# A change to a kernel

A Trainium2 kernel in Tile. Each change is traced through the code before it is run; then its result is given, and at the end why.

## The inputs

From the reference program:

~~~python
D_MODEL = 1024
BATCH = 1
SEQ = 1024
DEPTH = 2
GRID_W = 64
CTX_LEN = 256
N_EVEN = (DEPTH + 1) // 2
N_ODD = DEPTH // 2
EPS = 1e-6
CHUNK = 64
HA = 8
DKA = 64
DVA = 64
WA = HA * DVA
HB = 8
PB = 64
D_INNER = HB * PB
N_GROUPS = 2
D_STATE = 128
CONV_W = 5
XBC_DIM = D_INNER + 2 * N_GROUPS * D_STATE
REC_SPLITS = (HA * DKA, HA * DKA, HA * DKA, WA, WA, D_INNER, D_INNER, N_GROUPS * D_STATE, N_GROUPS * D_STATE, HB, HB)
IN_COLS = 3 * HA * DKA + 2 * WA + 2 * D_INNER + 2 * N_GROUPS * D_STATE + 2 * HB
H_C = 8
NOPE = 128
ROPE = 64
VH = 128
Q_LORA = 384
KV_LORA = 256
ROPE_THETA = 10000.0
Q_BLOCK = 128
ATTN_SCALE = 1.0 / math.sqrt(NOPE + ROPE)
N_EXPERTS = 16
EXPERT_FF = 1024
CAP_FACTOR = 2
kernel_name = 'hybrid_hgrn2_ssd_mla_ecmoe_diffusion'
~~~

The reference program's inputs, by name, type and shape:

~~~text
x: float32 [1, 1024, 1024]
c: float32 [1, 1024]
ctx: float32 [1, 256, 1024]
c_ctx: float32 [1024]
w_mod: float32 [2, 1024, 6144]
b_mod: float32 [2, 6144]
norm_mix: float32 [2, 1024]
norm_ffn: float32 [2, 1024]
norm_out: float32 [1024]
w_in: float32 [1, 1024, 4112]
w_out_rec: float32 [1, 1024, 1024]
conv_w: float32 [1, 5, 1024]
conv_b: float32 [1, 1024]
lb_gamma: float32 [2, 2, 512]
dt_bias: float32 [1, 2, 8]
a_log: float32 [1, 2, 8]
d_skip: float32 [1, 8]
hgrn_norm: float32 [1, 512]
mamba_norm: float32 [1, 512]
w_dq: float32 [1, 1024, 384]
q_norm: float32 [1, 384]
w_uq: float32 [1, 384, 1536]
w_dkv: float32 [1, 1024, 256]
kv_norm: float32 [1, 256]
w_ukv: float32 [1, 256, 2048]
w_kr: float32 [1, 1024, 64]
w_o: float32 [1, 1024, 1024]
w_router: float32 [2, 1024, 16]
w_gate: float32 [2, 16, 1024, 1024]
w_up: float32 [2, 16, 1024, 1024]
w_down: float32 [2, 16, 1024, 1024]
~~~

## The kernel

This version passes the check below. Parts that the changes do not touch are left out, as marked.

~~~python
import math
from contextlib import ExitStack
import numpy as np
import concourse.bass as bass
import concourse.tile as tile
from concourse import mybir
from concourse.masks import make_identity
F32 = mybir.dt.float32
F32R = mybir.dt.float32r
# ... lines 10 to 15 stand in the diff
PSUM = bass.MemoryType.PSUM
D = 1024
KT = 8
TC = 256
TL = 1024
T = TC + TL
NT = T // 128
EPS = 1e-6
NE = 16
GROUPS = ((0, 256), (256, 512), (768, 512))
class Kernel:
    def __init__(self, tc, io, out, scratch):
        self.tc, self.nc, self.io, self.out = tc, tc.nc, io, out
# ... lines 29 to 31 left out
    def mm3(self, out, a, b, first, last, skip=False):
        mm = self.nc.tensor.matmul
        mm(out, a[0], b[0], start=first, stop=False, skip_group_check=skip)
        mm(out, a[0], b[1], start=False, stop=False, skip_group_check=skip)
        mm(out, a[1], b[0], start=False, stop=last, skip_group_check=skip)
    def split(self, hi, lo, src):
        self.nc.scalar.activation(hi, src, AF.Copy)
        self.nc.vector.tensor_sub(lo, src, hi)
# ... lines 40 to 46 left out
    def constants(self):
        nc, io = self.nc, self.io
        c = self.c = self.ctx.enter_context(self.tc.tile_pool(name="consts", bufs=1))
        self.ident = c.tile([128, 128], F32, name="ident")
# ... lines 51 to 57 stand in the diff
        self.mods = self.scratch("mods", [2, 2, 6 * D])
        jp = c.tile([128, 128], F32, name="jp")
        nc.gpsimd.iota(jp, pattern=[[1, 128]], base=0, channel_multiplier=-1,
# ... lines 61 to 66 left out
    def layer0_constants(self, pool, psum):
        nc, io = self.nc, self.io
# ... lines 69 to 72 left out
        p = psum.tile([128, 512], F32, name="tp", tag="tp")
# ... lines 74 to 84 left out
        self.lb = pool.tile([128, 3, 8], F32, name="lb")
# ... lines 86 to 88 left out
    def ssd_constants(self, pool):
        nc, io = self.nc, self.io
        def mask(name, op):
            m = pool.tile([128, 128], F32, name=name)
            nc.vector.tensor_scalar(m, self.jp, 0.0, None, op0=op)
            return m
        self.le = mask("m_le", OP.is_ge)
        self.ge = mask("m_ge", OP.is_le)
        self.gt = mask("m_gt", OP.is_lt)
        self.lt = mask("m_lt", OP.is_gt)
        self.offd = mask("m_offd", OP.not_equal)
        self.ones = pool.tile([128, 128], F32, name="ones")
        nc.vector.memset(self.ones, 1.0)
        self.dtb = self.row_bcast(pool, "dtb", io["dt_bias"], 16)
        self.alog = self.row_bcast(pool, "alog", io["a_log"], 16)
        self.dsk = self.row_bcast(pool, "dsk", io["d_skip"], 8)
        self.mbn = self.row_bcast(pool, "mbn", io["mamba_norm"], 512)
    def gla_constants(self, pool):
        nc, io = self.nc, self.io
        self.amask = []
        for name, op in (("am_f", OP.is_ge), ("am_b", OP.is_le)):
            m = pool.tile([128, 128], F32, name=name)
            nc.vector.tensor_scalar(m, self.jp, 0.0, None, op0=op)
            nc.vector.memset(m[0:64, 64:128], 0.0)
            nc.vector.memset(m[64:128, 0:64], 0.0)
            for r in (32, 96):
                nc.vector.memset(m[r:r + 32, r - 32:r], 1.0 if op == OP.is_ge else 0.0)
# ... lines 116 to 122 stand in the diff
    def mod_inputs(self, pool, psum):
        nc, io = self.nc, self.io
        cc = pool.tile([48, 128], F32, name="cc")
        nc.sync.dma_start(cc[0:8, :], io["c"].rearrange("b (k p) -> (b k) p", p=128))
        nc.sync.dma_start(cc[8:16, :], io["c_ctx"].rearrange("(k p) -> k p", p=128))
        nc.sync.dma_start(cc[16:32, :], io["norm_mix"].rearrange("l (k p) -> (l k) p", p=128))
        nc.sync.dma_start(cc[32:48, :], io["norm_ffn"].rearrange("l (k p) -> (l k) p", p=128))
        p = psum.tile([128, 512], F32, name="tp", tag="tp")
        nc.tensor.transpose(p[:, :48], cc, self.ident[:48, :48])
        nc.vector.memset(self.sT, 0.0)
# ... lines 133 to 169 stand in the diff
            xs = []
            n = len(tiles)
            ss = pool.tile([128, n], F32, name="ss", bufs=2)
# ... lines 173 to 181 left out
            for k in range(KT):
                p = psum.tile([128, 512], F32, name="tp", tag=ptag, bufs=2)
# ... lines 184 to 188 left out
                nc.vector.tensor_scalar(a[:, :w], p[:, :w], self.G[l][:, i, k:k + 1],
                                        self.modT[l][:, 8 * i + k:8 * i + k + 1], op0=OP.mult, op1=OP.add)
                self.split(ahi[:, k, o], alo[:, k, o], a[:, :w])
    def load_x0(self, x, t):
# ... lines 193 to 232 stand in the diff
        nc.scalar.activation(u, u, AF.Exp, scale=-1.0)
        nc.vector.tensor_scalar(w1, u, 1.0, None, op0=OP.add)
# ... lines 235 to 244 left out
        self.la = pool.tile(n16, F32, name="la")
# ... lines 246 to 253 left out
        ps = psum.tile([128, 2, 512], F32, name="sA", tag="sA")[:, 0]
# ... lines 255 to 257 left out
        self.ex = pool.tile([128, 3, 2, NT, 8], F32, name="ex")
        nc.scalar.activation(self.ex.rearrange("p a d t h -> p (a d t h)"), ps[:, :480], AF.Exp)
        for d in range(2):
            nc.vector.tensor_mul(self.ex[:, 1, d], self.ex[:, 1, d], dt[:, :, 8 * d:8 * d + 8])
# ... lines 262 to 272 stand in the diff
            ps = psum.tile([128, 512], F32, name="mm", tag="mm")
            for k in range(KT):
                self.mm3(ps[:, :n], (hi[:, k, :], lo[:, k, :]),
                         (self.ahi[:, k, o:o + n], self.alo[:, k, o:o + n]), k == 0, k == KT - 1)
            evac(o, n, ps[:, :n])
    def slot(self, name, n=T):
        t = self.slots.tile([128, T + 8], F32, name=name, tag="slot", bufs=self.nslots)
        return t[:, :n]
    def conv_col(self, wp, psum, ct):
        nc = self.nc
        u = self.slot(f"cu{ct}", T + 8)
        for lo_, hi_ in ((0, 2), (258, 262), (1286, 1288)):
            nc.vector.memset(u[:, lo_:hi_], 0.0)
        def evac(o, n, p):
            s = 2 + o if o == 0 else 6 + o
            nc.scalar.activation(u[:, s:s + n], p, AF.Copy)
        self.project_t(wp, psum, 3072 + 128 * ct, evac)
        y = self.slot(f"cy{ct}", T + 8)
        w = lambda j: self.colp[:, 8 * j + ct:8 * j + ct + 1]
        n = T + 4
        nc.vector.tensor_scalar(y[:, :n], u[:, 0:n], w(0), None, op0=OP.mult)
        for j in range(1, 5):
            nc.vector.scalar_tensor_tensor(y[:, :n], u[:, j:j + n], w(j), y[:, :n], op0=OP.mult, op1=OP.add)
        c = self.slot(f"cc{ct}")
        b = self.colp[:, 40 + ct:41 + ct]
# ... lines 298 to 392 stand in the diff
                nc.vector.tensor_mul(yf[:, :256], yf[:, :256], z[:, :256])
                nc.vector.tensor_mul(yf[:, 256:], y, z[:, 256:])
                ss = work.tile([128, 1], F32, name="yss", bufs=2)
                nc.scalar.activation(z, yf, AF.Square, accum_out=ss)
# ... lines 397 to 477 stand in the diff
                hi_ = slice(lo_.start + 32, lo_.start + 64)
                both = slice(lo_.start, hi_.stop)
# ... lines 480 to 484 left out
                for h in range(2):
                    ch = slice(64 * h, 64 * h + 64)
                    for col, n, d, to in parts:
                        nc.tensor.matmul(p[32 * j:32 * j + 32, h, col:col + n],
                                         self.zero[ch, :] if d is None else res[d][0][ch, so],
                                         res[d or 0][1][ch, to], start=True, stop=True, skip_group_check=True)
            am = [work.tile([128, 2, 2, 64], F32, name=f"am{d}", bufs=2) for d in range(2)]
# ... lines 492 to 500 stand in the diff
                ops = []
                for half in range(2):
                    n = 2 * blk + half
# ... lines 504 to 519 stand in the diff
        nc.vector.tensor_mul(g, g, self.hgn[:, None, 128 * c:128 * c + 128].to_broadcast([128, NT, 128]))
        nc.vector.tensor_mul(oh, oh, r.rearrange("p (t h) -> p t h", h=2)[:, :, :, None].to_broadcast([128, NT, 2, 64]))
# ... lines 522 to 524 left out
    def row_const(self, pool, name, src, bufs=1, parts=128):
# ... lines 526 to 528 left out
    def out_weights(self, pool, w):
        hi = pool.tile([128, KT, D], F32R, name="owh")
        lo = pool.tile([128, KT, D], F32R, name="owl")
        for k in range(KT):
            raw = pool.tile([128, D], F32, name="owr", bufs=2)
# ... lines 534 to 554 left out
        ss = pool.tile([128, 1], F32, name="rss", bufs=2)
        nc.scalar.activation(h, xm, AF.Square, accum_out=ss)
# ... lines 557 to 564 left out
        for half in range(2):
            p = psum.tile([128, 512], F32, name="tp", tag="tp", bufs=2)
# ... lines 567 to 620 left out
        raw = ring.tile(shape, F32, name="wc", tag="wc", bufs=self.nraw)
        nc.sync.dma_start(raw, src)
        hi = pool.tile(shape, F32R, name="wch", tag="wch", bufs=self.nsplit)
        lo = pool.tile(shape, F32R, name="wcl", tag="wcl", bufs=self.nsplit)
# ... lines 625 to 627 left out
        nc, io = self.nc, self.io
        two = len(routes) == 2
        rows = [xs[0], xs[1].rearrange("t (j f) -> (t j) f", j=4) if two else None]
        wg, wu, wd = io["w_gate"][l], io["w_up"][l], io["w_down"][l]
        tp = lambda: psum.tile([128, 512], F32, name="tp", tag="tp", bufs=2)
# ... lines 633 to 743 left out
    def tail(self, l, w_out, fetch, streams):
        tc, nc, io = self.tc, self.nc, self.io
        with tc.tile_pool(name=f"m{l}c", bufs=1, reuse_waits="tile") as mc, \
                tc.tile_pool(name=f"m{l}r", bufs=1, reuse_waits="tile") as ring:
            aff = [mc.tile([NE, n], F32, name=f"aff{n}") for n in (TL, TC)[:len(streams)]]
            with tc.tile_pool(name=f"m{l}m", bufs=1, reuse_waits="tile") as pool, \
                    tc.tile_pool(name=f"m{l}p", bufs=1, space=PSUM, reuse_waits="tile") as psum:
# ... lines 751 to 773 left out
            with tc.tile_pool(name=f"m{l}x", bufs=1, reuse_waits="tile") as pool, \
                    tc.tile_pool(name=f"m{l}q", bufs=1, space=PSUM, reuse_waits="tile") as psum:
# ... lines 776 to 789 left out
        for half in range(2):
            p = psum.tile([128, 512], F32, name="tp", tag="tp", bufs=2)
# ... lines 792 to 820 left out
    def split_weight(self, pool, name, src, shape, bufs=1, view=None):
        raw = pool.tile(shape, F32, name=name + "r", bufs=bufs)
        dst = raw if view is None else view(raw)
        for k in range(shape[1]):
            self.nc.sync.dma_start(dst[:, k], src[:, k])
        hi = pool.tile(shape, F32R, name=name + "h", bufs=bufs)
        lo = pool.tile(shape, F32R, name=name + "l", bufs=bufs)
# ... lines 828 to 830 left out
        nc, io = self.nc, self.io
# ... lines 832 to 868 left out
        ss = pool.tile([128, 2], F32, name="lss", bufs=2)
# ... lines 870 to 884 left out
        p = psum.tile([128, 512], F32, name="tp", tag="tp", bufs=2)
# ... lines 886 to 896 left out
        p = psum.tile([128, 512], F32, name="tp", tag="tp", bufs=2)
# ... lines 898 to 900 left out
        p = psum.tile([128, 512], F32, name="qr", tag="qr", bufs=1)
        for k in range(3):
            self.mm3(p, (cqt[0][:, k, lo_], cqt[1][:, k, lo_]), (wqr[0][:, k, :], wqr[1][:, k, :]), k == 0, k == 2)
        qr = pool.tile([128, 8, 64], F32, name="qr", bufs=2)
# ... lines 905 to 907 left out
        nc, io = self.nc, self.io
        cqt, ckt, krs = lat
        scale = 1.0 / math.sqrt(192.0)
        wkv = io["w_ukv"][0].rearrange("(k p) (h c) -> p k h c", p=128, c=256)
        wuq = io["w_uq"][0].rearrange("(k p) (h c) -> p k h c", p=128, c=192)
        tp = lambda: psum.tile([128, 512], F32, name="tp", tag="tp", bufs=2)
# ... lines 914 to 986 left out
                    o = pool.tile([128, 256], F32, name="oh", bufs=2)
                    nc.scalar.activation(o, p[:, :256], AF.Copy)
                    nc.gpsimd.dma_start(self.od[h, :, 256 * qp:256 * qp + 256], o)
    def layer1(self):
        tc = self.tc
        with tc.tile_pool(name="l1c", bufs=1, reuse_waits="tile") as pc:
            cqt = [pc.tile([128, 3, TL], F32R, name=f"cqt{j}") for j in range(2)]
            ckt = [pc.tile([128, 2, T], F32R, name=f"ckt{j}") for j in range(2)]
            krs = pc.tile([128, T], F32R, name="krs")
# ... lines 996 to 1002 stand in the diff
                self.attention(lat, pool, psum)
    def final_norm(self):
        nc = self.nc
        with self.tc.tile_pool(name="fin", bufs=1, reuse_waits="tile") as pool:
            g = self.row_const(pool, "no", self.io["norm_out"])
            for t in range(8):
# ... lines 1009 to 1012 left out
                ss = pool.tile([128, 1], F32, name="fss", bufs=4)
# ... lines 1014 to 1037 left out
    def _layer0(self, stop):
        tc, nc = self.tc, self.nc
        self.igz = self.scratch("igz", [4, 128, NT, 384])
        self.y0 = self.scratch("y0", [T, 256])
        self.ocat = self.scratch("ocat", [T, D])
        with tc.tile_pool(name="l0a", bufs=1) as pa, \
                tc.tile_pool(name="l0ps", bufs=1, space=PSUM) as psum:
            class PS:
                def tile(_, shape, dt, name=None, tag=None, bufs=2):
                    return psum.tile(shape, dt, name=name, tag=tag, bufs=2)
            ps = PS()
# ... lines 1049 to 1077 stand in the diff
    ang = np.stack([pos // 64, pos % 64], 1).astype(np.float32)[:, :, None] * inv
    return np.concatenate([np.cos(ang).reshape(TL, 32), np.sin(ang).reshape(TL, 32)], 1).astype(np.float32)
# ... lines 1080 to 1082 left out
def kernel(**inputs):
# ... lines 1084 to 1086 left out
    arrays, io = {}, {}
    for name in _INS:
        a = np.ascontiguousarray(inputs[name])
        arrays[f"in_{name}"] = a
        io[name] = nc.dram_tensor(f"in_{name}", a.shape, mybir.dt.from_np(a.dtype), kind="ExternalInput").ap()
    arrays["rope"] = rope_table()
    io["rope"] = nc.dram_tensor("rope", (TL, 64), F32, kind="ExternalInput").ap()
    out = nc.dram_tensor("out", (1, TL, D), F32, kind="ExternalOutput").ap()
    with tile.TileContext(nc) as tc:
        Kernel(tc, io, out, lambda name, shape, dt=F32: tc.dram_tile(shape, dt, name=name)).build()
    r = _run(nc, [arrays], core_ids=[0])
    return r.results[0]["out"]
~~~

## The check

Each version is built for the chip and then run in the instruction-level simulator with its race detector on. The run must end, and the outputs must be finite and agree with the reference within bounds. A version can fail by a data race, a semaphore race, a deadlock, NaN or inf, wrong values, a read of memory that it has not written, or a refusal by the build. The simulator fills memory that was never written with NaN and refuses most reads of bytes that still belong to an earlier tile. Tile gives a tile its slot at its first write; tiles of one tag take their slots in the order in which the code first writes them, while other ready work may be reordered; a deadlock over slots is found when the kernel is built. The race detector takes semaphore waits and drains, with what follows from them, as order. Queue order serves between TensorE's matmuls and transposes, except in the row-tile case below; on another engine it does not order a compute instruction's write after an earlier compute instruction's read, whatever the distance. It also counts as data races, when nothing orders them, two engines on one PSUM bank and 32-partition quadrant, reads included; two matmuls from different row tiles of one tiling mode into one bank and quadrant; and two Pool instructions in which different Q7 cores both read or both write the same 16 partitions, the cores being counted from each operand's start partition. A wait on an engine's compute instruction covers its earlier compute instructions. Most reads of SBUF or PSUM bytes last written under another tensor's name are refused, padding included.

## Change 1, to the kernel above

~~~diff
--- before.py
+++ after.py
@@ -10,6 +10,7 @@
 I32 = mybir.dt.int32
 U32 = mybir.dt.uint32
 U8 = mybir.dt.uint8
+BF16 = mybir.dt.bfloat16
 AF = mybir.ActivationFunctionType
 OP = mybir.AluOpType
 AX = mybir.AxisListType
@@ -51,7 +52,7 @@
         make_identity(nc, self.ident)
         self.mhalf = c.tile([128, 32], F32, name="mhalf")
         nc.vector.memset(self.mhalf, -0.5)
-        self.modT = [c.tile([128, 96], F32, name=f"modT{l}") for l in range(2)]
+        self.modT = [c.tile([128, 32], F32, name=f"modT{l}") for l in range(2)]
         self.G = [c.tile([128, 2, 8], F32, name=f"G{l}") for l in range(2)]
         self.gnT = c.tile([128, 32], F32, name="gnT")
         self.sT = c.tile([128, KT, 32], F32, name="sT")
@@ -116,7 +117,7 @@
             self.amask.append(m.rearrange("p (c t) -> p c t", c=2)[:, None, :, :].to_broadcast([128, 2, 2, 64]))
         self.zero = pool.tile([128, 32], F32, name="zero")
         nc.vector.memset(self.zero, 0.0)
-        self.reset = pool.tile([128, T], F32, name="reset")
+        self.reset = pool.tile([128, T], BF16, name="reset")
         nc.vector.memset(self.reset, 1.0)
         nc.vector.memset(self.reset[:, 0:T:64], 0.0)
         self.hgn = self.row_bcast(pool, "hgn", io["hgrn_norm"], 512)
@@ -133,37 +134,36 @@
         for i in range(2):
             nc.scalar.activation(self.sT[:, :, i], p[:, 8 * i:8 * i + 8], AF.Silu)
         nc.vector.tensor_copy(self.gnT, p[:, 16:48])
-    def mod_round(self, l, r, pool, psum, ptag):
+    def mod_round(self, l, r, pool, psum, ptag, wtile=None, column=False):
         nc, io = self.nc, self.io
         ps = psum.tile([128, 2, 512], F32, name="mod", tag=ptag)[:, 0]
-        bm = pool.tile([128, 512], F32, name="bm", bufs=2)
+        small = dict(tag="wraw", bufs=2) if wtile else dict(bufs=1)
+        bm = pool.tile([128, 512], F32, name="bm", **small)
         b = io["b_mod"]
         nc.gpsimd.dma_start(bm, bass.AP(tensor=b.tensor, offset=b.offset + l * 6 * D + 2048 * r,
                                         ap=[[512, 4], [0, 32], [1, 512]]))
         for k in range(KT):
-            w = pool.tile([128, 2048], F32, name="wm", bufs=3)
+            w = wtile() if wtile else pool.tile([128, 2048], F32, name="wm", bufs=3)
             nc.sync.dma_start(w, io["w_mod"][l, 128 * k:128 * k + 128, 2048 * r:2048 * r + 2048])
             for j in range(4):
                 nc.tensor.matmul(ps[32 * j:32 * j + 32, :], self.sT[:, k, :], w[:, 512 * j:512 * j + 512],
                                  start=(k == 0), stop=(k == KT - 1), skip_group_check=True)
-        mv = pool.tile([128, 512], F32, name="mv", bufs=2)
+        mv = pool.tile([128, 512], F32, name="mv", **small)
         nc.vector.tensor_add(mv, ps, bm)
         for i in range(2):
             dst = self.mods[l, i, 2048 * r:2048 * r + 2048].rearrange("(j f) -> j f", f=512)
-            (nc.sync if r == 0 else nc.gpsimd).dma_start(dst, mv[i::32, :])
-    def mod_columns(self, l, pool, psum, first, ptag="tp"):
-        nc = self.nc
-        n = 2 if first else 6
-        mr = pool.tile([96, 128], F32, name="mr", bufs=1)
-        for v in range(n):
-            src = self.mods[l, :, D * v:D * v + D].rearrange("i (k p) -> i k p", p=128)
-            nc.sync.dma_start(mr[16 * v:16 * v + 16, :], src)
-        p = psum.tile([128, 512], F32, name="tp", tag=ptag)
-        nc.tensor.transpose(p[:, :16 * n], mr[:16 * n, :], self.ident[:16 * n, :16 * n])
-        nc.vector.tensor_copy(self.modT[l][:, :16 * n], p[:, :16 * n])
-        for i in range(2):
-            nc.vector.scalar_tensor_tensor(self.G[l][:, i, :], self.modT[l][:, 16 + 8 * i:24 + 8 * i], 1.0,
-                                           self.gnT[:, 8 * l:8 * l + 8], op0=OP.add, op1=OP.mult)
+            nc.gpsimd.dma_start(dst, mv[i::32, :])
+        if column:
+            p = psum.tile([128, 512], F32, name="tp", tag="tp", bufs=2)
+            for c in range(4):
+                nc.tensor.transpose(p[:, 128 * c:128 * c + 128], mv[:, 128 * c:128 * c + 128], self.ident)
+            src = p.rearrange("p (c j r) -> p j c r", c=4, r=32)
+            dst = self.modT[l].rearrange("p (v i j c) -> p v i j c", v=2, i=2, c=4)
+            for i in range(2):
+                for v in range(2):
+                    nc.vector.tensor_copy(dst[:, v, i], src[:, 2 * v:2 * v + 2, :, i])
+                nc.vector.scalar_tensor_tensor(self.G[l][:, i, :], self.modT[l][:, 16 + 8 * i:24 + 8 * i], 1.0,
+                                               self.gnT[:, 8 * l:8 * l + 8], op0=OP.add, op1=OP.mult)
     def a_transposed(self, l, groups, load, pool, psum, ahi, alo, ptag="tp", base=0):
         nc = self.nc
         for i, tiles in groups:
@@ -193,40 +193,42 @@
         src = self.io["ctx"][0, 128 * t:128 * t + 128, :] if t < 2 else \
             self.io["x"][0, 128 * (t - 2):128 * (t - 2) + 128, :]
         self.nc.sync.dma_start(x, src)
-    def token_major(self, pool, psum):
-        nc, io = self.nc, self.io
-        w_in = io["w_in"][0].rearrange("(k p) n -> p k n", p=128)
-        for c in range(4):
-            hi = pool.tile([128, KT, 388], F32R, name="whi", bufs=2)
-            lo = pool.tile([128, KT, 388], F32R, name="wlo", bufs=2)
-            for q in range(4):
-                raw = pool.tile([128, 2, 388], F32, name="wraw", bufs=3)
-                ks = slice(2 * q, 2 * q + 2)
-                for j, base in enumerate((1536, 2048, 2560)):
-                    nc.sync.dma_start(raw[:, :, 128 * j:128 * j + 128],
-                                      w_in[:, ks, base + 128 * c:base + 128 * c + 128])
-                nc.sync.dma_start(raw[:, :, 384:388], w_in[:, ks, 4096 + 4 * c:4100 + 4 * c])
-                self.split(hi[:, ks, :], lo[:, ks, :], raw)
-            for t in range(NT):
-                ps = psum.tile([128, 512], F32, name="mm", tag="mm")
-                o = slice(128 * t, 128 * t + 128)
-                for k in range(KT):
-                    self.mm3(ps[:, :388], (self.ahi[:, k, o], self.alo[:, k, o]), (hi[:, k, :], lo[:, k, :]),
-                             k == 0, k == KT - 1)
-                tm = pool.tile([128, 384], F32, name="tm", bufs=3)
-                sg = pool.tile([128, 128], F32, name="sgz", bufs=3)
-                nc.scalar.activation(tm[:, 0:128], ps[:, 0:128], AF.Copy)
-                nc.scalar.activation(tm[:, 128:256], ps[:, 128:256], AF.Sigmoid)
-                nc.scalar.activation(sg, ps[:, 256:384], AF.Sigmoid)
-                nc.vector.tensor_mul(tm[:, 256:384], ps[:, 256:384], sg)
-                nc.vector.tensor_copy(self.dt[:, t, 4 * c:4 * c + 4], ps[:, 384:388])
-                nc.gpsimd.dma_start(self.igz[c, :, t, :].rearrange("p (j f) -> p j f", j=3),
-                                    tm.rearrange("p (j f) -> p j f", j=3))
+    def wslot(self, wp, n, dt=F32R):
+        return wp.tile([128, n], dt, name="w", tag="w", bufs=4)
+    def token_major(self, kind, half, wp, psum):
+        nc = self.nc
+        w_in = self.io["w_in"][0].rearrange("(k p) n -> p k n", p=128)
+        j = "igz".index(kind)
+        col = 1536 + 512 * j + 256 * half
+        n = 264 if kind == "z" else 256
+        hi = self.wslot(wp, KT * 264).rearrange("p (k n) -> p k n", n=264)[:, :, :n]
+        lo = self.wslot(wp, KT * 264).rearrange("p (k n) -> p k n", n=264)[:, :, :n]
+        for q in range(4):
+            raw = wp.tile([128, 2, 264], F32, name="wraw", bufs=2)
+            ks = slice(2 * q, 2 * q + 2)
+            nc.sync.dma_start(raw[:, :, :256], w_in[:, ks, col:col + 256])
+            if kind == "z":
+                nc.sync.dma_start(raw[:, :, 256:264], w_in[:, ks, 4096 + 8 * half:4104 + 8 * half])
+            self.split(hi[:, ks, :], lo[:, ks, :], raw[:, :, :n])
+        for t in range(NT):
+            ps = psum.tile([128, 512], F32, name="mm", tag="mm")
+            o = slice(128 * t, 128 * t + 128)
+            for k in range(KT):
+                self.mm3(ps[:, :n], (self.ahi[:, k, o], self.alo[:, k, o]), (hi[:, k, :], lo[:, k, :]),
+                         k == 0, k == KT - 1)
+            tm = wp.tile([128, 256], F32, name="tm", bufs=2)
+            nc.scalar.activation(tm, ps[:, :256], AF.Copy if kind == "i" else AF.Sigmoid)
+            if kind == "z":
+                nc.vector.tensor_mul(tm, ps[:, :256], tm)
+                nc.vector.tensor_copy(self.dt[:, t, 8 * half:8 * half + 8], ps[:, 256:264])
+            nc.gpsimd.dma_start(self.igz[2 * half:2 * half + 2, :, t, 128 * j:128 * j + 128]
+                                .rearrange("c p n -> p c n"), tm.rearrange("p (c n) -> p c n", c=2))
     def step_sizes(self, pool, work, psum):
         nc = self.nc
         n16 = [128, NT, 16]
         dt = self.dt
-        w = lambda name: work.tile(n16, F32, name=name)
+        tmp = self.slot("sp").rearrange("p (j t h) -> p j t h", t=NT, h=16)
+        w = lambda name: tmp[:, ("sp_u", "sp_w", "sp_d", "sp_l", "sp_r").index(name)]
         nc.vector.tensor_add(dt, dt, self.dtb[:, None, :].to_broadcast(n16))
         u, w1, d, l, r = w("sp_u"), w("sp_w"), w("sp_d"), w("sp_l"), w("sp_r")
         nc.scalar.activation(u, dt, AF.Abs)
@@ -262,11 +264,11 @@
     def project_t(self, wp, psum, col, evac):
         nc = self.nc
         w_in = self.io["w_in"][0].rearrange("(k p) n -> p k n", p=128)
-        hi = wp.tile([128, KT, 128], F32R, name="chi", bufs=2)
-        lo = wp.tile([128, KT, 128], F32R, name="clo", bufs=2)
-        for q in range(4):
-            raw = wp.tile([128, 2, 128], F32, name="craw", bufs=4)
-            ks = slice(2 * q, 2 * q + 2)
+        w = self.wslot(wp, 2 * KT * 128).rearrange("p (j k n) -> p j k n", j=2, n=128)
+        hi, lo = w[:, 0], w[:, 1]
+        for q in range(2):
+            raw = wp.tile([128, 4, 128], F32, name="craw", tag="wraw", bufs=2)
+            ks = slice(4 * q, 4 * q + 4)
             nc.sync.dma_start(raw, w_in[:, ks, col:col + 128])
             self.split(hi[:, ks, :], lo[:, ks, :], raw)
         for o, n in GROUPS:
@@ -298,95 +300,110 @@
         nc.scalar.activation(c[:, 0:TC], y[:, 0:TC], AF.Silu, bias=b)
         nc.scalar.activation(c[:, TC:], y[:, TC + 4:T + 4], AF.Silu, bias=b)
         return c
-    def ssd_group(self, g, wp, work, psum):
-        nc = self.nc
+    def ssd_columns(self, g, wp, psum):
+        ct = self.conv_col(wp, psum, 6 + g)
         bt = self.conv_col(wp, psum, 4 + g)
-        ct = self.conv_col(wp, psum, 6 + g)
-        xt = [self.conv_col(wp, psum, 2 * g + j) for j in range(2)]
+        return ct, bt, [self.conv_col(wp, psum, 2 * g + j) for j in range(2)]
+    def ssd_turn(self, cols, psum):
+        nc = self.nc
+        ct, bt, xt = cols
         btok = self.slot("btok").rearrange("p (t n) -> p t n", n=128)
         xtok = [self.slot(f"xtok{j}").rearrange("p (t n) -> p t n", n=256) for j in range(2)]
-        for t0 in range(0, NT, 4):
-            n = min(4, NT - t0)
-            p = psum.tile([128, 512], F32, name="tp", tag="tp")
-            for j in range(n):
-                nc.tensor.transpose(p[:, 128 * j:128 * j + 128], bt[:, 128 * (t0 + j):128 * (t0 + j) + 128], self.ident)
-            nc.scalar.activation(btok[:, t0:t0 + n, :], p[:, :128 * n].rearrange("p (t n) -> p t n", n=128), AF.Copy)
-        x_of = lambda b: xtok[b // 5][:, b % 5, :]
         for b in range(NT):
             p = psum.tile([128, 512], F32, name="tp", tag="tp")
-            for j in range(2):
-                nc.tensor.transpose(p[:, 128 * j:128 * j + 128], xt[j][:, 128 * b:128 * b + 128], self.ident)
-            nc.scalar.activation(x_of(b), p[:, :256], AF.Copy)
+            o = slice(128 * b, 128 * b + 128)
+            for j, src in enumerate((*xt, bt)):
+                nc.tensor.transpose(p[:, 128 * j:128 * j + 128], src[:, o], self.ident)
+            nc.scalar.activation(xtok[b // 5][:, b % 5, :], p[:, :256], AF.Copy)
+            nc.scalar.activation(btok[:, b, :], p[:, 256:384], AF.Copy)
+        return ct, bt, btok, xtok
+    def ssd_scan(self, g, cols, work, psum):
+        nc = self.nc
+        ct, bt, btok, xtok = cols
+        x_of = lambda b: xtok[b // 5][:, b % 5, :]
         hs = slice(4 * g, 4 * g + 4)
         h64 = lambda ap: ap.rearrange("p (h v) -> p h v", v=64)
+        head = lambda ap: ap[:, :, None].to_broadcast([128, 4, 64])
+        two = lambda: psum.tile([128, 2, 512], F32, name="sA", tag="sA")
+        def gained(d, b, p):
+            xw = work.tile([128, 256], F32, name="xw", bufs=2)
+            nc.vector.tensor_mul(h64(xw), h64(x_of(b)), head(self.ex[:, 1, d, b, hs]))
+            nc.tensor.matmul(p, btok[:, b, :], xw, start=True, stop=True)
         def update(d, b, s_in, s_out, p):
-            xw = work.tile([128, 256], F32, name="xw", bufs=3)
-            nc.vector.tensor_mul(h64(xw), h64(x_of(b)), self.ex[:, 1, d, b, hs][:, :, None].to_broadcast([128, 4, 64]))
-            nc.tensor.matmul(p[:, :256], btok[:, b, :], xw, start=True, stop=True)
             if s_in is None:
-                nc.vector.tensor_copy(s_out, p[:, :256])
+                nc.vector.tensor_copy(s_out, p)
                 return
-            tmp = work.tile([128, 256], F32, name="stmp", bufs=2)
-            nc.vector.tensor_mul(h64(tmp), h64(s_in), self.ex[:, 2, d, b, hs][:, :, None].to_broadcast([128, 4, 64]))
-            nc.vector.tensor_add(s_out, tmp, p[:, :256])
+            nc.vector.tensor_mul(h64(s_out), h64(s_in), head(self.ex[:, 2, d, b, hs]))
+            nc.vector.tensor_add(s_out, s_out, p)
         sb = [self.slot(f"sb{j}").rearrange("p (t n) -> p t n", n=256) for j in range(2)]
         sb_of = lambda b: sb[b // 5][:, b % 5, :]
         order = [1, 0] + list(range(9, 1, -1))
-        for j in range(NT - 1):
-            b, nb = order[j], order[j + 1]
-            update(1, b, sb_of(b) if j else None, sb_of(nb),
-                   psum.tile([128, 2, 512], F32, name="sA", tag="sA")[:, 0])
-        s = None
-        for b in range(NT):
+        for j0 in range(0, NT - 1, 3):
+            part = [(j, order[j]) for j in range(j0, j0 + 3)]
+            p = two()
+            ps = (p[:, 0, 0:256], p[:, 0, 256:512], p[:, 1, 0:256])
+            for (j, b), q in zip(part, ps):
+                gained(1, b, q)
+            for (j, b), q in zip(part, ps):
+                update(1, b, sb_of(b) if j else None, sb_of(order[j + 1]), q)
+        def kernel_of(b):
             o = slice(128 * b, 128 * b + 128)
-            p1 = psum.tile([128, 2, 512], F32, name="sA", tag="sA")
-            pd, py, p = p1[:, 0], p1[:, 1, 0:256], p1[:, 1, 256:512]
-            nc.tensor.matmul(p[:, :128], bt[:, o], ct[:, o], start=True, stop=True)
+            p = two()
+            pd, pc = p[:, 0], p[:, 1, 0:128]
+            nc.tensor.matmul(pc, bt[:, o], ct[:, o], start=True, stop=True)
             cb = work.tile([128, 128], F32, name="cb", bufs=2)
-            nc.vector.tensor_mul(cb, p[:, :128], self.offd)
+            nc.vector.tensor_mul(cb, pc, self.offd)
             dg = work.tile([128, 1], F32, name="dg", bufs=2)
             jk = work.tile([128, 128], F32, name="jk", bufs=1)
-            nc.vector.scalar_tensor_tensor(jk, p[:, :128], 1.0, self.ident, op0=OP.mult, op1=OP.mult, accum_out=dg)
+            nc.vector.scalar_tensor_tensor(jk, pc, 1.0, self.ident, op0=OP.mult, op1=OP.mult, accum_out=dg)
             co = work.tile([128, 4], F32, name="co", bufs=2)
             nc.vector.scalar_tensor_tensor(co, self.dt2[:, b, hs], dg, self.dsk[:, hs], op0=OP.mult, op1=OP.add)
             for h in range(4):
                 for d, (lm, wm) in enumerate(((self.gt, self.le), (self.lt, self.ge))):
                     q = 8 * d + 4 * g + h
-                    L = work.tile([128, 128], F32, name="L", bufs=4)
-                    nc.vector.tensor_scalar(L, lm, self.la[:, b, q:q + 1], None, op0=OP.mult)
+                    L = work.tile([128, 128], F32, name="L", bufs=6)
+                    nc.scalar.activation(L, lm, AF.Copy, scale=self.la[:, b, q:q + 1])
                     nc.vector.scalar_tensor_tensor(L, self.ident, self.lndt[:, b, q:q + 1], L, op0=OP.mult, op1=OP.add)
                     nc.tensor.matmul(pd[:, 128 * h:128 * h + 128], L, wm, start=(d == 0), stop=(d == 1))
             m = work.tile([128, 4, 128], F32, name="m", bufs=2)
             nc.scalar.activation(m, pd.rearrange("p (h t) -> p h t", t=128), AF.Exp)
             nc.vector.tensor_mul(m, m, cb[:, None, :].to_broadcast([128, 4, 128]))
+            return m, co
+        s = None
+        nxt = kernel_of(0)
+        for b in range(NT):
+            o = slice(128 * b, 128 * b + 128)
+            m, co = nxt
+            if b + 1 < NT:
+                nxt = kernel_of(b + 1)
+            p = two()
+            py, pu = p[:, 1, 0:256], p[:, 1, 256:512]
+            st = (s, sb_of(b) if b != 1 else None)
+            for d in range(2):
+                if st[d] is not None:
+                    nc.tensor.matmul(p[:, 0, 256 * d:256 * d + 256], ct[:, o], st[d], start=True, stop=True)
+            if b < NT - 1:
+                gained(0, b, pu)
             for h in range(4):
                 nc.tensor.matmul(py[:, 64 * h:64 * h + 64], m[:, h, :], x_of(b)[:, 64 * h:64 * h + 64],
                                  start=True, stop=True)
-            y = work.tile([128, 256], F32, name="y", bufs=2)
-            nc.vector.tensor_mul(h64(y), h64(x_of(b)), co[:, :, None].to_broadcast([128, 4, 64]))
-            nc.vector.tensor_add(y, y, py)
-            p2 = psum.tile([128, 2, 512], F32, name="sA", tag="sA")
-            st = (s, sb_of(b) if b != 1 else None)
-            if any(a is not None for a in st):
-                pi = p2[:, 0]
-                for d in range(2):
-                    if st[d] is not None:
-                        nc.tensor.matmul(pi[:, 256 * d:256 * d + 256], ct[:, o], st[d], start=True, stop=True)
-                for d in range(2):
-                    if st[d] is not None:
-                        w = work.tile([128, 256], F32, name="yw", bufs=2)
-                        nc.vector.tensor_mul(h64(w), h64(pi[:, 256 * d:256 * d + 256]),
-                                             self.ex[:, 0, d, b, hs][:, :, None].to_broadcast([128, 4, 64]))
-                        nc.vector.tensor_add(y, y, w)
             if b < NT - 1:
                 s2 = work.tile([128, 256], F32, name="sf", bufs=2)
-                update(0, b, s, s2, p2[:, 1])
+                update(0, b, s, s2, pu)
                 s = s2
+            y = work.tile([128, 256], F32, name="y", bufs=2)
+            nc.vector.tensor_mul(h64(y), h64(x_of(b)), head(co))
+            nc.vector.tensor_add(y, y, py)
+            for d in range(2):
+                if st[d] is not None:
+                    w = work.tile([128, 256], F32, name="yw", bufs=2)
+                    nc.vector.tensor_mul(h64(w), h64(p[:, 0, 256 * d:256 * d + 256]), head(self.ex[:, 0, d, b, hs]))
+                    nc.vector.tensor_add(y, y, w)
             if g == 0:
                 nc.gpsimd.dma_start(self.y0[o, :], y)
             else:
-                yf = work.tile([128, 512], F32, name="yf", bufs=2)
-                z = work.tile([128, 512], F32, name="z", bufs=2)
+                yf = work.tile([128, 512], F32, name="yf", bufs=1)
+                z = work.tile([128, 512], F32, name="z", bufs=1)
                 nc.sync.dma_start(yf[:, :256], self.y0[o, :])
                 nc.sync.dma_start(z.rearrange("p (c n) -> p c n", n=128),
                                   self.igz[:, :, b, 256:384].rearrange("c p n -> p c n"))
@@ -397,81 +414,92 @@
                 r = self.rstd(work, ss, 1, 512)
                 nc.vector.scalar_tensor_tensor(yf, yf, r, self.mbn, op0=OP.mult, op1=OP.mult)
                 nc.gpsimd.dma_start(self.ocat[o, 512:1024], yf)
-    def gla_pair(self, c, wp, work, psum):
-        nc = self.nc
-        v = self.slot("v").rearrange("p (t n) -> p t n", n=128)
-        nc.sync.dma_start(v, self.igz[c, :, :, 0:128])
+    def gla_columns(self, c, wp, psum):
+        nc = self.nc
         q = self.slot("q")
         def evac_q(o, n, p):
-            s = work.tile([128, 512], F32, name="qs", bufs=2)
-            nc.scalar.activation(s[:, :n], p, AF.Sigmoid)
-            nc.vector.tensor_mul(q[:, o:o + n], p, s[:, :n])
+            nc.scalar.activation(q[:, o:o + n], p, AF.Sigmoid)
+            nc.vector.tensor_mul(q[:, o:o + n], p, q[:, o:o + n])
         self.project_t(wp, psum, 128 * c, evac_q)
-        res = []
-        c64 = lambda ap: ap.rearrange("p (n t) -> p n t", t=64)
+        ks = []
         for d in range(2):
             k = self.slot(f"k{d}")
             self.project_t(wp, psum, 512 * (d + 1) + 128 * c,
                            lambda o, n, p, k=k: nc.scalar.activation(k[:, o:o + n], p, AF.Sigmoid))
+            ks.append(k)
+        return q, ks
+    def gla_gates(self, c, q, ks, work):
+        nc = self.nc
+        c64 = lambda ap: ap.rearrange("p (n t) -> p n t", t=64)
+        res = []
+        for d, k in enumerate(ks):
             lb = lambda j: self.lb[:, j, 4 * d + c:4 * d + c + 1]
-            la = self.slot(f"la{d}")
-            nc.scalar.activation(la, k, AF.Ln, scale=lb(1), bias=lb(0))
+            b = self.slot(f"b{d}")
+            nc.scalar.activation(b, k, AF.Ln, scale=lb(1), bias=lb(0))
             nc.vector.tensor_scalar(k, k, lb(2), lb(1), op0=OP.mult, op1=OP.add)
-            b = la
             if d == 0:
-                nc.vector.tensor_tensor_scan(b, self.reset, la, 0.0, op0=OP.mult, op1=OP.add)
+                nc.vector.tensor_tensor_scan(b, self.reset, b, 0.0, op0=OP.mult, op1=OP.add)
                 ref, last = 32, 63
             else:
-                nc.vector.tensor_tensor_scan(b[:, ::-1], self.reset, la[:, ::-1], 0.0, op0=OP.mult, op1=OP.add)
+                nc.vector.tensor_tensor_scan(b[:, ::-1], self.reset, b[:, ::-1], 0.0, op0=OP.mult, op1=OP.add)
                 ref, last = 31, 0
+            ga = work.tile([128, 3, 20], F32, name=f"ga{d}", bufs=2)
             br = work.tile([128, 20], F32, name="br", bufs=2)
             nc.vector.tensor_copy(br, b[:, ref:T:64])
-            ga = work.tile([128, 3, 20], F32, name="ga", bufs=2)
             nc.vector.tensor_sub(ga[:, 0], b[:, last:T:64], br)
             nc.vector.tensor_copy(ga[:, 1], b[:, last:T:64])
             nc.vector.tensor_copy(ga[:, 2], br)
             nc.scalar.activation(ga, ga, AF.Exp)
             nc.vector.tensor_sub(c64(b), c64(b), br[:, :, None].to_broadcast([128, 20, 64]))
-            e = self.slot(f"e{d}")
-            nc.scalar.activation(e, b, AF.Exp, scale=-1.0)
-            nc.vector.tensor_mul(k, k, e)
+            for o, n in GROUPS:
+                e = work.tile([128, 512], F32, name="e", bufs=2)
+                nc.scalar.activation(e[:, :n], b[:, o:o + n], AF.Exp, scale=-1.0)
+                nc.vector.tensor_mul(k[:, o:o + n], k[:, o:o + n], e[:, :n])
             nc.scalar.activation(b, b, AF.Exp)
             nc.vector.tensor_mul(b, b, q)
-            qi = self.slot(f"qi{d}")
-            nc.vector.tensor_mul(c64(qi), c64(b), ga[:, 2, :, None].to_broadcast([128, 20, 64]))
-            kt = self.slot(f"kt{d}").rearrange("p (t n) -> p t n", n=128)
-            for t0 in range(0, NT, 4):
-                n = min(4, NT - t0)
-                p = psum.tile([128, 512], F32, name="tp", tag="tp")
-                for j in range(n):
-                    nc.tensor.transpose(p[:, 128 * j:128 * j + 128], k[:, 128 * (t0 + j):128 * (t0 + j) + 128],
-                                        self.ident)
-                nc.scalar.activation(kt[:, t0:t0 + n, :], p[:, :128 * n].rearrange("p (t n) -> p t n", n=128), AF.Copy)
-            ts = c64(self.slot(f"ts{d}"))
-            order = list(range(20)) if d == 0 else [3, 2, 1, 0] + list(range(19, 3, -1))
-            for j0 in range(0, 19, 10):
-                part = order[j0:min(j0 + 10, 19)]
-                p = psum.tile([128, 2, 512], F32, name="sA", tag="sA")
-                for j, n in enumerate(part):
-                    ro = slice(64 * (n % 2), 64 * (n % 2) + 64)
-                    for h in range(2):
-                        ch = slice(64 * h, 64 * h + 64)
-                        nc.tensor.matmul(p[ch, n % 2, 64 * (j // 2):64 * (j // 2) + 64], kt[ro, n // 2, ch], v[ro, n // 2, ch],
-                                         start=True, stop=True)
-                for j, n in enumerate(part):
-                    u = p[:, n % 2, 64 * (j // 2):64 * (j // 2) + 64]
-                    nxt = ts[:, order[j0 + j + 1], :]
-                    if j0 + j == 0:
-                        nc.vector.tensor_scalar(nxt, u, ga[:, 0, n:n + 1], None, op0=OP.mult)
-                    else:
-                        w = work.tile([128, 64], F32, name="vacc", bufs=3)
-                        nc.vector.tensor_scalar(w, u, ga[:, 0, n:n + 1], None, op0=OP.mult)
-                        nc.vector.scalar_tensor_tensor(nxt, ts[:, n, :], ga[:, 1, n:n + 1], w,
-                                                       op0=OP.mult, op1=OP.add)
-            res.append((k, b, ts, qi))
-        oh = self.slot("oh").rearrange("p (t h v) -> p t h v", h=2, v=64)
-        for blk in range(NT):
-            o = slice(128 * blk, 128 * blk + 128)
+            res.append((k, b, ga))
+        return res
+    def gla_states(self, d, k, ga, v, work, psum):
+        nc = self.nc
+        ts = self.slot(f"ts{d}").rearrange("p (n t) -> p n t", t=64)
+        order = list(range(20)) if d == 0 else [3, 2, 1, 0] + list(range(19, 3, -1))
+        s = None
+        for j0 in range(0, 20, 8):
+            part = order[j0:min(j0 + 8, 19)]
+            blocks = sorted({n // 2 for n in order[j0:j0 + 8]})
+            pt = psum.tile([128, 512], F32, name="tp", tag="tp")
+            for j, blk in enumerate(blocks):
+                nc.tensor.transpose(pt[:, 128 * j:128 * j + 128], k[:, 128 * blk:128 * blk + 128], self.ident)
+            kt = work.tile([128, 4, 128], F32, name="kt", bufs=2)
+            m = len(blocks)
+            nc.scalar.activation(kt[:, :m, :], pt[:, :128 * m].rearrange("p (t n) -> p t n", n=128), AF.Copy)
+            p = psum.tile([128, 2, 512], F32, name="sA", tag="sA")
+            at = lambda n: p[:, n % 2, 64 * blocks.index(n // 2):64 * blocks.index(n // 2) + 64]
+            for n in part:
+                ro = slice(64 * (n % 2), 64 * (n % 2) + 64)
+                for h in range(2):
+                    ch = slice(64 * h, 64 * h + 64)
+                    nc.tensor.matmul(at(n)[ch], kt[ro, blocks.index(n // 2), ch], v[ro, n // 2, ch],
+                                     start=True, stop=True)
+            for j, n in enumerate(part):
+                nxt = order[j0 + j + 1]
+                w = work.tile([128, 64], F32, name="vw", bufs=3)
+                nc.scalar.activation(w, at(n), AF.Copy, scale=ga[:, 0, n:n + 1])
+                if s is not None:
+                    s2 = work.tile([128, 64], F32, name=f"vs{d}", bufs=2)
+                    nc.vector.scalar_tensor_tensor(s2, s, ga[:, 1, n:n + 1], w, op0=OP.mult, op1=OP.add)
+                    s = s2
+                else:
+                    s = w
+                nc.vector.tensor_scalar(ts[:, nxt, :], s, ga[:, 2, nxt:nxt + 1], None, op0=OP.mult)
+        return ts
+    def gla_scan(self, c, res, wp, work, psum):
+        nc = self.nc
+        v = work.tile([128, NT, 128], F32, name="v", bufs=1)
+        nc.sync.dma_start(v, self.igz[c, :, :, 0:128])
+        res = [(k, b, self.gla_states(d, k, ga, v, work, psum)) for d, (k, b, ga) in enumerate(res)]
+        oh = work.tile([128, NT, 2, 64], F32, name="oh", bufs=1)
+        def scores(blk):
             p = psum.tile([128, 2, 512], F32, name="sA", tag="sA")
             for j in range(4):
                 lo_ = slice(128 * blk + 64 * (j // 2), 128 * blk + 64 * (j // 2) + 32)
@@ -492,9 +520,13 @@
             for d in range(2):
                 nc.vector.tensor_mul(am[d], p[:, :, None, 64 * d:64 * d + 64].to_broadcast([128, 2, 2, 64]),
                                      self.amask[d])
-            a = am[0]
-            nc.vector.tensor_add(a, am[0], am[1])
-            a = a.rearrange("p h c t -> p h (c t)")
+            nc.vector.tensor_add(am[0], am[0], am[1])
+            return p, am[0].rearrange("p h c t -> p h (c t)")
+        nxt = scores(0)
+        for blk in range(NT):
+            p, a = nxt
+            if blk + 1 < NT:
+                nxt = scores(blk + 1)
             po = p[:, :, 128:192]
             for h in range(2):
                 ch = slice(64 * h, 64 * h + 64)
@@ -504,16 +536,17 @@
                     for d, first in ((0, 0), (1, 3)):
                         if n != first:
                             ops.append((po[64 * half:64 * half + 64, h, :],
-                                        res[d][3][ch, 64 * n:64 * n + 64], res[d][2][ch, n, :]))
+                                        res[d][1][ch, 64 * n:64 * n + 64], res[d][2][ch, n, :]))
                 nc.tensor.matmul(po[:, h, :], a[:, h, :], v[:, blk, ch], start=True, stop=not ops,
                                  skip_group_check=True)
                 for j, (out, l, r) in enumerate(ops):
                     nc.tensor.matmul(out, l, r, start=False, stop=(j == len(ops) - 1), skip_group_check=True)
             nc.scalar.activation(oh[:, blk], po, AF.Copy)
-        sq = self.slot("sq").rearrange("p (t h v) -> p t h v", h=2, v=64)
-        nc.scalar.activation(sq, oh, AF.Square)
         ss = work.tile([128, NT, 2], F32, name="oss", bufs=1)
-        nc.vector.tensor_reduce(ss, sq, AX.X, OP.add)
+        for t0 in range(0, NT, 5):
+            sq = work.tile([128, 5, 2, 64], F32, name="sq", bufs=1)
+            nc.scalar.activation(sq, oh[:, t0:t0 + 5], AF.Square)
+            nc.vector.tensor_reduce(ss[:, t0:t0 + 5], sq, AX.X, OP.add)
         r = self.rstd(work, ss.rearrange("p t h -> p (t h)"), 20, 64)
         g = self.slot("g").rearrange("p (t n) -> p t n", n=128)
         nc.sync.dma_start(g, self.igz[c, :, :, 128:256])
@@ -996,7 +1029,6 @@
             lat = (cqt, ckt, krs)
             with tc.tile_pool(name="l1a", bufs=1, reuse_waits="tile") as pool, \
                     tc.tile_pool(name="l1p", bufs=1, space=PSUM, reuse_waits="tile") as psum:
-                self.mod_columns(1, pool, psum, False, "qr")
                 self.latents(lat, pool, psum)
             with tc.tile_pool(name="l1h", bufs=1, reuse_waits="tile") as pool, \
                     tc.tile_pool(name="l1s", bufs=1, space=PSUM, reuse_waits="tile") as psum:
@@ -1049,29 +1081,40 @@
             self.ahi = pa.tile([128, KT, T], F32R, name="ahi")
             self.alo = pa.tile([128, KT, T], F32R, name="alo")
             self.dt = pa.tile([128, NT, 16], F32, name="dt")
-            with tc.tile_pool(name="l0b", bufs=1) as pb:
-                self.mod_inputs(pb, ps)
-                self.mod_round(0, 0, pb, ps, "sA")
-                self.mod_columns(0, pb, ps, True)
-                self.a_transposed(0, [(1, [0, 1]), (0, [2, 3, 4, 5]), (0, [6, 7, 8, 9])], self.load_x0,
-                                  pb, ps, self.ahi, self.alo)
-                self.token_major(pb, ps)
-                for l, r in ((0, 1), (0, 2), (1, 0), (1, 1), (1, 2)):
-                    self.mod_round(l, r, pb, ps, "sA")
-            with tc.tile_pool(name="l0c", bufs=1, reuse_waits="tile") as pc, \
-                    tc.tile_pool(name="l0w", bufs=1, reuse_waits="tile") as wp, \
-                    tc.tile_pool(name="l0s", bufs=1, reuse_waits="tile") as self.slots:
-                self.nslots = 11
-                self.layer0_constants(pc, ps)
-                with tc.tile_pool(name="l0ssd", bufs=1, reuse_waits="tile") as work:
-                    self.ssd_constants(work)
-                    self.step_sizes(work, work, ps)
-                    for g in range(2):
-                        self.ssd_group(g, wp, work, ps)
-                with tc.tile_pool(name="l0gla", bufs=1, reuse_waits="tile") as work:
-                    self.gla_constants(work)
-                    for c in range(4):
-                        self.gla_pair(c, wp, work, ps)
+            with tc.tile_pool(name="l0w", bufs=1) as wp:
+                with tc.tile_pool(name="l0b", bufs=1) as pb:
+                    self.mod_inputs(pb, ps)
+                    self.mod_round(0, 0, pb, ps, "sA", column=True)
+                    self.a_transposed(0, [(1, [0, 1]), (0, [2, 3, 4, 5]), (0, [6, 7, 8, 9])], self.load_x0,
+                                      pb, ps, self.ahi, self.alo)
+                with tc.tile_pool(name="l0c", bufs=1, reuse_waits="tile") as pc, \
+                        tc.tile_pool(name="l0s", bufs=1, reuse_waits="tile") as self.slots:
+                    self.nslots = 10
+                    tm = lambda kind, half: self.token_major(kind, half, wp, ps)
+                    self.layer0_constants(pc, ps)
+                    tm("z", 0)
+                    tm("z", 1)
+                    with tc.tile_pool(name="l0ssd", bufs=1, reuse_waits="tile") as work:
+                        self.ssd_constants(work)
+                        self.step_sizes(work, work, ps)
+                        cols = self.ssd_columns(0, wp, ps)
+                        self.ssd_scan(0, self.ssd_turn(cols, ps), work, ps)
+                        tm("g", 0)
+                        cols = self.ssd_columns(1, wp, ps)
+                        tm("g", 1)
+                        self.ssd_scan(1, self.ssd_turn(cols, ps), work, ps)
+                        tm("i", 0)
+                        tm("i", 1)
+                    with tc.tile_pool(name="l0gla", bufs=1, reuse_waits="tile") as work:
+                        self.gla_constants(work)
+                        cols = self.gla_columns(0, wp, ps)
+                        for c in range(4):
+                            res = self.gla_gates(c, *cols, work)
+                            cols = self.gla_columns(c + 1, wp, ps) if c < 3 else None
+                            self.gla_scan(c, res, wp, work, ps)
+                        wtile = lambda: self.wslot(wp, 2048, F32)
+                        for l, r in ((0, 1), (0, 2), (1, 0), (1, 1), (1, 2)):
+                            self.mod_round(l, r, wp, ps, "sA", wtile, column=(l == 1 and r == 0))
 def rope_table():
     pos = np.arange(TL)
     inv = (np.float32(10000.0) ** (-np.arange(16, dtype=np.float32) / np.float32(16))).astype(np.float32)
~~~

### Trace

1. The hunks in order:
 - BF16 name added; `modT` shrinks to [128,32]; `reset` becomes bf16.
 - `mod_round` gains `wtile`/`column`; `bm` and `mv` may share tag "wraw" (2 slots). `mod_columns` is removed.
 - `wslot` adds tag "w" (4 slots); `token_major` runs per kind and half.
 - `step_sizes` temporaries move into slot "sp"; `project_t` uses "w" and "wraw".
 - SSD is split into columns, turn and scan, with `kernel_of` one block ahead on PSUM "sA".
 - GLA is split into columns, gates, states and scan, with `scores` one block ahead.
 - `_layer0` is reordered; `nslots` goes from 11 to 10.

2. Does the new column path fill `modT` as the old one did? Row 32j+i of `mv` holds features 512j..512j+511 for input i. After four transposes, column 128c+32j+r of `p` at partition q holds feature 512j+128c+q of row r. `src[:, 2 * v:2 * v + 2, :, i]` is [128,2,4], as is `dst[:, v, i]`. The destination column is 16v+8i+4j+c, so k = 4j+c, which agrees with the reads `8 * i + k` and `16 + 8 * i`. All 128 rows of `mv` are defined, since `bm` is broadcast over 32 rows and the matmuls write 32 rows for each j. Layout agrees.

3. Are columns 32 to 95 of `modT` still read? The old code filled only 32 of them for layer 0, and `tail` serves both layers; the printed readers use 0 to 31. Other readers would stand in left-out lines. `modT[1]` and `G[1]` are now written by round (1,0) before layer 1, and `c` outlives it. The removed read of `self.mods` took only its own wait with it.

4. Tag "wraw" in the late rounds: the first writes run bm, mv, bm, mv. `bm` dies at `tensor_add`; `mv` dies after its DMAs and transposes. Every release that a later first write needs comes from earlier code. Tag "w": `token_major` holds two, `project_t` one, each `wtile` one; 4 slots suffice.

5. `token_major`: z columns start at 1536+1024+256·half = 2560+256·half, and dt columns at 4096+8·half go to `self.dt[:, t, 8 * half:...]`. The bytes `raw[:, :, 256:264]` are unwritten for i and g; is that padding read? `raw[:, :, :n]` with n=256 stops before it, and so do the matmul operands. The store's [2,128,128] destination is permuted to p,c,n, matching `tm`. Both z halves precede `step_sizes` and the reads of `igz[..., 256:384]`; i and g precede GLA. No unwritten read.

6. `step_sizes`: 1280/(10·16) = 8 planes, and five names take planes 0 to 4. Lines 235 to 244 and 246 to 253 are left out, so whether another name or a longer life occurs cannot be seen.

7. Slots in SSD: a conv column needs cu, cy, cc. At the last column 3 cc plus 3 are live, 6, or 7 with sp. `ssd_turn` adds btok and two xtok to four cc: 7. The scan holds ct, bt, btok, xtok0, xtok1, sb0, sb1: 7. Group 1's columns come after scan 0 in code, so they may wait for it but scan 0 never waits for them. At most 8 of 10.

8. Backward states: order is 1,0,9,...,2. Trip j0=0 has b=1,0,9 and writes states 0,9,8; j0=3 handles 8,7,6; j0=6 handles 5,4,3 and writes 2 last. State 1 is never written and `b != 1` avoids reading it. `xw` has 2 slots for three `gained` calls, each freed by its matmul. The matmuls into bank 0's two halves are single-shot with `start=True`; a clear of written bits does not harm data, as nothing accumulates there.

9. PSUM "sA", 2 slots of two banks. `kernel_of(0)` takes one; at b=0 `kernel_of(1)` takes the next, then `two()` needs `kernel_of(0)`'s, which is freed by the Exp and the reads of `pc`. At b=5, `kernel_of(6)` needs one freed by scan block 4, all earlier code. `m` and `co` have 2 slots, one current and one ahead. `sf`: s2 is written while s lives, 2. At b=9 no `gained` and no `update` run. In `pd`, each head's start/accumulate pair is adjacent, so the next head's clear comes after the sum is complete. No cycle.

10. Is `nc.scalar.activation(L, lm, AF.Copy, scale=...)` legal? The Trainium skill's ScalarE page lets scale be a per-partition [128,1] pointer, and `self.la[:, b, q:q + 1]` is one. The same holds for `vw` from PSUM, which ScalarE may read.

11. The bf16 `reset` in `tensor_tensor_scan`: the Vector engine computes in fp32, 0 and 1 are exact in bf16, and the output `b` stays F32. The scan was in place before too, because `b = la`.

12. GLA slots: q,k0,k1 (3); gates add b0,b1 (5); q dies; the next columns add 3, making 7; ts0,ts1 make 9; `g` comes after k, b and ts of this pair are last read. Peak 9 of 10. `ga0` and `ga1` have separate tags, so d=1 does not displace d=0.

13. `gla_states`: for d=1, j0=0 has chunks 3,2,1,0,19,18,17,16, blocks {0,1,8,9}; j0=8 has blocks 4 to 7; j0=16 has chunks 7,6,5 of blocks {2,3}. `kt` holds at most 4 blocks and `at(n)` ends by column 256. Row tiles 0 and 64 could collide, but bank `n % 2` matches `ro`, so each row tile has its own bank. `s = w` keeps a "vw" slot only until the next trip; `vs{d}` needs 2. Scaling `ts` by `ga[:, 2, nxt]` replaces scaling `b` per chunk; it is the same factor on the contraction channel. The first chunks 0 and 3 are skipped by `n != first`. Arithmetic unchanged.

14. `scores` ahead: p(0) and p(1) fill "sA"; `scores(2)` follows the Copy of `po` for block 0. `am0` and `am1` have 2 slots each for blk and blk+1. `v` and `oh` with one slot are reallocated only after the previous pair's code. Bank sharing between `am` reads and `po` writes is within one tile, which Tile serializes by bank.

15. Space in GLA, bytes per partition: ahi/alo/dt 82560; w 33792, wraw 4224, tm 2048; slots 51520; sum 174144. Work: masks 1024, zero 128, reset 2560, hgn 2048, ga 1024, br 192, e 4096, vw 768, vs 1024, kt 4096, v 5120, oh 5120, am 4096, oss 96, sq 2560: 33952. Printed constants about 2688. Total 210784 against about 212800, leaving some 2000 for `l0c` (lb 96, `colp` 256), `rstd` and left-out tiles. SSD's work comes to about 30000, less. The left-out constants decide the margin, so this total is incomplete.

16. No printed line gives a race, a cycle or a wrong value. The riskiest new access is the look-ahead on "sA" with `am`/`m` double buffers, closed by the evacuations standing before the next call. The remaining doubt is space in the GLA phase, where the printed sum fits narrowly. The forecast is a pass.

Verdict before the run: it passes the check (chance of passing: 77 in 100).

### Result

The version passed the check.

## Why change 1 passed

A near version deadlocked:

~~~text
DeadlockException: Deadlock detected!
Tile bm_9252 (needed by I-9253, InstDMACopy from kernel.py::141) is waiting for a slot of tag 'bm' (without tag= or offset=, a tile's tag is its name) of pool 'l0gla' (bufs=1); all of that tag's slots are held by bm_9197.
Tile craw_7516 (needed by I-7517, InstDMACopy from kernel.py::270) is waiting for a slot of tag 'wraw' of pool 'l0w' (bufs=2); all of that tag's slots are held by craw_7428, craw_7432.
Tile w_7427 (needed by I-7430, InstActivation from kernel.py::38) is waiting for a slot of tag 'w' (without tag= or offset=, a tile's tag is its name) of pool 'l0w' (bufs=4); all of that tag's slots are held by w_6249, w_6340, w_6428, w_7336.
[cut]
~~~

From that version to this one (the hunks that bear on the fault; 5 others are left out):

~~~diff
--- before.py
+++ after.py
@@ -494,8 +496,8 @@
     def gla_scan(self, c, res, wp, work, psum):
         nc = self.nc
-        v = self.slot("v").rearrange("p (t n) -> p t n", n=128)
+        v = work.tile([128, NT, 128], F32, name="v", bufs=1)
         nc.sync.dma_start(v, self.igz[c, :, :, 0:128])
         res = [(k, b, self.gla_states(d, k, ga, v, work, psum)) for d, (k, b, ga) in enumerate(res)]
-        oh = self.slot("oh").rearrange("p (t h v) -> p t h v", h=2, v=64)
+        oh = work.tile([128, NT, 2, 64], F32, name="oh", bufs=1)
         def scores(blk):
             p = psum.tile([128, 2, 512], F32, name="sA", tag="sA")
~~~

The version holds because the GLA look-ahead fits the ten slots of `self.nslots = 10`. `gla_columns(c + 1, ...)` stands before `gla_scan(c, ...)`, so the next pair's q and two k tiles take slots first. With this pair's two k, two b and two `ts` tiles, nine are live. `g` would be at most the tenth. The lines that keep this right are `v = work.tile([128, NT, 128], F32, name="v", bufs=1)` and `oh = work.tile([128, NT, 2, 64], F32, name="oh", bufs=1)`.

In the near version both came from `self.slot`: v made ten and oh was the eleventh. `oh` receives the first block's copy. The other ten are still needed by this scan or by the next pair's gates, so no slot frees.

The printed message does not name tag "slot"; it is cut. Its entries fit as likely consequences. The spacing of w_6249, w_6340, w_6428 suggests one later pair's three projections, whose evacuations need slots. w_7336 and w_7427 then begin the following pair, and the closing rounds' bm waits behind them. The rule, that a tag's first writes follow code order, comes from the stated check; the counts come from the code.

On a chip. No chip run of this version is shown, and a pass in the simulator leaves that open.

The trace in hindsight. Step 12 decided it: it counts nine slots, with v and oh outside the tag, though it does not quote the two lines that put them there. Step 16 instead names the "sA" look-ahead as the riskiest access.

Step 9 is false in "`kernel_of(6)` needs one freed by scan block 4": at b=5 the holders are kernel_of(5)'s and block 4's tiles, and either release serves. Both come from earlier code, so its closure stands.

Step 15's sums recount to 174144, 33952 and 210784. The pass settles its doubt about space, and the doubts of steps 3 and 6, which rested on left-out lines, for this build and run.

To carry over. When a change calls the next iteration's tile-producing code before the current iteration's consumer, count the live tiles of each shared tag at each of the consumer's first writes, the prefetched ones included, against the slot count.
